# A change to a kernel

A Trainium2 kernel in Tile. Each change is traced through the code before it is run; then its result is given, and at the end why.

## The inputs

From the reference program:

~~~python
D_MODEL = 1024
BATCH = 1
SEQ = 2048
DEPTH = 1
GLA_HEADS = 4
GLA_WIDTH = 512
GLA_DV = GLA_WIDTH // GLA_HEADS
GLA_DK = GLA_DV // 2
GLA_KEY = GLA_HEADS * GLA_DK
GATE_RANK = 16
GATE_NORMALIZER = 16.0
GLA_CHUNK = 64
SG_GROUPS = 4
SG_WIDTH = 512
SG_CH = SG_WIDTH // SG_GROUPS
SG_CHUNK = 128
MIX_WIDTH = GLA_WIDTH + SG_WIDTH
D_FF = -(-8 * D_MODEL // (3 * 256)) * 256
NORM_EPS = 1e-5
W_Q = GLA_KEY
W_K = GLA_KEY
W_V = GLA_WIDTH
W_GLR = GATE_RANK
W_GOUT = GLA_WIDTH
W_SU = SG_WIDTH
W_SV = SG_WIDTH
IN_COLS = W_Q + W_K + W_V + W_GLR + W_GOUT + W_SU + W_SV
SPLITS = (W_Q,
          W_Q + W_K,
          W_Q + W_K + W_V,
          W_Q + W_K + W_V + W_GLR,
          W_Q + W_K + W_V + W_GLR + W_GOUT,
          W_Q + W_K + W_V + W_GLR + W_GOUT + W_SU)
kernel_name = "gla_sgu_parallel_hybrid_block"
_first_inputs = setup_inputs
_narrow_inputs = setup_inputs
~~~

The reference program's inputs, by name, type and shape:

~~~text
x: float32 [1, 2048, 1024]
norm1_w: float32 [1, 1024]
w_in: float32 [1, 1024, 2576]
w_gate_up: float32 [1, 16, 256]
b_gate_up: float32 [1, 256]
gla_norm_w: float32 [1, 128]
sg_ln_w: float32 [1, 4, 128]
sg_ln_b: float32 [1, 4, 128]
sg_w_s: float32 [1, 4, 128, 128]
sg_b_s: float32 [1, 4, 128]
w_out: float32 [1, 1024, 1024]
norm2_w: float32 [1, 1024]
w_ffn_gate: float32 [1, 1024, 2816]
w_ffn_up: float32 [1, 1024, 2816]
w_ffn_down: float32 [1, 2816, 1024]
final_norm_w: float32 [1024]
~~~

## The kernel

This version passes the check below. Lines that stand in the diff are not repeated here, as marked.

~~~python
from contextlib import ExitStack
import concourse.bass as bass
import concourse.tile as tile
from concourse import mybir
from concourse.masks import make_identity
from concourse._compat import with_exitstack
F32 = mybir.dt.float32
F32R = mybir.dt.float32r
I32 = mybir.dt.int32
BF16 = mybir.dt.bfloat16
AF = mybir.ActivationFunctionType
ALU = mybir.AluOpType
P = 128
D = 1024
T = 2048
NB = 512
TT = NB // P
KD = D // P
HEADS = 4
DK = 64
DV = 128
RANK = 16
# ... lines 23 to 29 stand in the diff
def hybrid_block(ctx, tc, x, norm1_w, w_in, w_gate_up, b_gate_up, gla_norm_w, sg_ln_w, sg_ln_b,
                 sg_w_s, sg_b_s, w_out, norm2_w, w_ffn_gate, w_ffn_up, w_ffn_down, final_norm_w, out):
    nc = tc.nc
# ... lines 33 to 43 stand in the diff
    def ps():
# ... lines 45 to 110 stand in the diff
    def load_w(srcs, a, b):
        raw = view(rawp, F32, "raw", a, b)
        o = 0
        for s in srcs:
            nc.sync.dma_start(raw[:, :, o:o + s.shape[2]], s)
            o += s.shape[2]
# ... lines 117 to 124 stand in the diff
        nc.tensor.matmul(o, lhsT=lh, rhs=rl, start=False, stop=False)
        nc.tensor.matmul(o, lhsT=lh, rhs=rh, start=False, stop=last)
    def rsq(dst, ss, n, k):
        nc.vector.tensor_scalar(dst, ss, 1.0 / n, EPS, ALU.mult, ALU.add)
        nc.gpsimd.tensor_tensor(dst, dst, half[:, :k], ALU.pow)
    def row_rstd(src):
        junk = tp.tile([P, D], BF16, name="junk", tag="tp")
        st = sm.tile([P, 2], F32, name="st")
        nc.scalar.activation(junk, src, AF.Square, accum_out=st[:, 0:1])
        rsq(st[:, 1:2], st[:, 0:1], D, 1)
# ... lines 135 to 353 stand in the diff
def kernel(**inputs):
    import numpy as _np
    import concourse.bacc as _bacc
    import concourse.tile as _tile
    from concourse import mybir as _mybir
    from concourse.bass_utils import run_bass_kernel_spmd as _run
    nc = _bacc.Bacc("TRN2", target_bir_lowering=False, num_devices=1)
    arrays, args = {}, []
    for name in _INS:
        a = _np.ascontiguousarray(inputs[name])
        arrays[f"in_{name}_dram"] = a
        args.append(nc.dram_tensor(f"in_{name}_dram", a.shape, _mybir.dt.from_np(a.dtype), kind="ExternalInput").ap())
    for i, (shape, dtype) in enumerate(_OUTS):
        dt = _mybir.dt.from_np(_np.dtype(dtype))
        args.append(nc.dram_tensor(f"out_{i}_dram", shape, dt, kind="ExternalOutput").ap())
    with _tile.TileContext(nc) as tc:
        hybrid_block(tc, *args)
    r = _run(nc, [arrays], core_ids=[0])
    got = tuple(r.results[0][f"out_{i}_dram"] for i in range(len(_OUTS)))
    return got[0]
~~~

## The check

Each version is built for the chip and then run in the instruction-level simulator with its race detector on. The run must end, and the outputs must be finite and agree with the reference within bounds. A version can fail by a data race, a semaphore race, a deadlock, NaN or inf, wrong values, a read of memory that it has not written, or a refusal by the build. The simulator fills memory that was never written with NaN and refuses most reads of bytes that still belong to an earlier tile. Tile gives a tile its slot at its first write; tiles of one tag take their slots in the order in which the code first writes them, while other ready work may be reordered; a deadlock over slots is found when the kernel is built.

## Change 1, to the kernel above

~~~diff
--- before.py
+++ after.py
@@ -23,7 +23,7 @@
 CH = 64
 DFF = 2816
 NF = DFF // P
-FH = NF // 2
+FCH = (8, 8, 6)
 EPS = 1e-5
 C_V, C_GLR, C_GOUT, C_SU, C_SV = 512, 1024, 1040, 1552, 2064
 @with_exitstack
@@ -33,11 +33,10 @@
     x2, o2 = x[0], out[0]
     w_in, w_out, w_g, w_u, w_d = w_in[0], w_out[0], w_ffn_gate[0], w_ffn_up[0], w_ffn_down[0]
     const = ctx.enter_context(tc.tile_pool(name="const", bufs=1))
-    big = ctx.enter_context(tc.tile_pool(name="big", bufs=11))
-    xp = ctx.enter_context(tc.tile_pool(name="xp", bufs=4))
-    gp = ctx.enter_context(tc.tile_pool(name="gp", bufs=1))
-    rawp = ctx.enter_context(tc.tile_pool(name="rawp", bufs=3))
+    big = ctx.enter_context(tc.tile_pool(name="big", bufs=14))
+    rawp = ctx.enter_context(tc.tile_pool(name="rawp", bufs=2))
     wp = ctx.enter_context(tc.tile_pool(name="wp", bufs=4))
+    xsp = ctx.enter_context(tc.tile_pool(name="xsp", bufs=2))
     tp = ctx.enter_context(tc.tile_pool(name="tp", bufs=5))
     sm = ctx.enter_context(tc.tile_pool(name="sm", bufs=4))
     psp = ctx.enter_context(tc.tile_pool(name="psp", bufs=8, space=bass.MemoryType.PSUM))
@@ -45,66 +44,33 @@
         return psp.tile([P, 512], F32, name="ps", tag="ps")
     def bigt(dt, name):
         return big.tile([P, 4, 512], dt, name=name, tag="big")
+    def tpt(name, dt=F32):
+        return tp.tile([P, 512], dt, name=name, tag="tp")
     def f32(ap):
         return ap.bitcast(F32)
+    bg = []
+    def tick():
+        for g in list(bg):
+            if next(g, bg) is bg:
+                bg.remove(g)
+    def finish(g):
+        while g in bg:
+            if next(g, bg) is bg:
+                bg.remove(g)
+    def start(g):
+        bg.append(g)
+        return g
+    half = const.tile([P, 4], F32, name="half")
+    nc.vector.memset(half, -0.5)
     ident = const.tile([P, P], F32, name="ident")
     make_identity(nc, ident)
-    NV = 8 + 8 + 2 + 4
-    vecs = const.tile([NV, P], F32, name="vecs")
-    nc.sync.dma_start(vecs[0:8], norm1_w.rearrange("o (t p) -> (o t) p", p=P))
-    nc.sync.dma_start(vecs[8:16], norm2_w.rearrange("o (t p) -> (o t) p", p=P))
-    nc.sync.dma_start(vecs[16:18], b_gate_up.rearrange("o (t p) -> (o t) p", p=P))
-    nc.sync.dma_start(vecs[18:22], sg_ln_w[0])
-    pv = ps()
-    nc.tensor.transpose(pv[:, :NV], vecs, ident[:NV, :NV])
-    cols = const.tile([P, NV], F32, name="cols")
-    nc.vector.tensor_copy(cols, pv[:, :NV])
-    n1c, n2c, bgc, lnwc = cols[:, 0:8], cols[:, 8:16], cols[:, 16:18], cols[:, 18:22]
-    fw = const.tile([P, D], F32, name="fw")
-    nc.sync.dma_start(fw, final_norm_w.partition_broadcast(P))
-    gnw = const.tile([P, DV], F32, name="gnw")
-    nc.sync.dma_start(gnw, gla_norm_w[0].partition_broadcast(P))
-    wup = const.tile([RANK, 2 * P], F32, name="wup")
-    nc.sync.dma_start(wup, w_gate_up[0])
-    half = const.tile([P, 4], F32, name="half")
-    nc.vector.memset(half, -0.5)
-    zeros = const.tile([P, P], F32, name="zeros")
-    nc.vector.memset(zeros, 0.0)
-    carry = const.tile([P, NB // CH, CH], F32, name="carry")
-    nc.vector.memset(carry, 1.0)
-    nc.vector.memset(carry[:, :, 0:1], 0.0)
-    ones = const.tile([P, P], F32, name="ones")
-    nc.vector.memset(ones, 1.0)
-    keep = const.tile([P, P], F32, name="keep")
-    nc.gpsimd.affine_select(keep, ones, [[1, P]], ALU.is_ge, 0.0, base=0, channel_multiplier=-1)
-    nc.vector.memset(keep[0:CH, CH:P], 0.0)
-    keep_i = keep.bitcast(I32)
-    wsT = const.tile([P, 4, P], F32, name="wsT")
-    sgb = const.tile([P, 4, P], F32, name="sgb")
-    lnb_bc = tp.tile([P, 4, P], F32, name="lnb_bc", tag="tp")
-    bs_bc = tp.tile([1, 4, P], F32, name="bs_bc", tag="tp")
-    nc.sync.dma_start(lnb_bc, sg_ln_b[0].partition_broadcast(P))
-    nc.sync.dma_start(bs_bc, sg_b_s[0].unsqueeze(0))
-    for g in range(4):
-        wraw = tp.tile([P, 512], F32, name="wraw", tag="tp")
-        nc.sync.dma_start(wraw[:, :P], sg_w_s[0, g])
-        nc.gpsimd.affine_select(wraw[:, P:2 * P], wraw[:, :P], [[-1, P]], ALU.is_ge, 0.0, base=0, channel_multiplier=1)
-        pw = ps()
-        nc.tensor.transpose(pw[:, :P], wraw[:, P:2 * P], ident)
-        nc.vector.tensor_copy(wsT[:, g, :], pw[:, :P])
-        pb = ps()
-        nc.tensor.matmul(pb[:, :P], lhsT=lnb_bc[:, g, :], rhs=wsT[:, g, :], start=True, stop=False)
-        nc.tensor.matmul(pb[:, :P], lhsT=ones[0:1, :], rhs=bs_bc[:, g, :], start=False, stop=True)
-        nc.vector.tensor_copy(sgb[:, g, :], pb[:, :P])
-    state = const.tile([P, 2, DV], F32, name="state0")
-    nc.vector.memset(state, 0.0)
-    def split(hi, lo, src, scale=None):
-        if scale is None:
-            nc.scalar.copy(hi, src)
-            nc.vector.tensor_tensor(lo, src, f32(hi), ALU.subtract)
-        else:
-            nc.scalar.activation(hi, src, AF.Copy, scale=scale)
-            nc.vector.scalar_tensor_tensor(lo, src, scale, f32(hi), ALU.mult, ALU.subtract)
+    def row_const(w, n, name):
+        t = const.tile([P, n], F32, name=name)
+        nc.sync.dma_start(t, w.partition_broadcast(P))
+        return t
+    def split(hi, lo, src):
+        nc.scalar.copy(hi, src)
+        nc.vector.tensor_tensor(lo, src, f32(hi), ALU.subtract)
     def view(pool, dt, name, a, b):
         t = pool.tile([P, 1024], dt, name=name, tag=name)
         return t[:, :a * b].rearrange("p (a b) -> p a b", b=b)
@@ -117,8 +83,6 @@
         hi, lo = view(wp, F32R, "whi", a, b), view(wp, F32R, "wlo", a, b)
         split(hi, lo, raw)
         return hi, lo
-    def stat_w(w, c0):
-        return load_w([w[:, c0:c0 + P].rearrange("(k p) c -> p k c", p=P)], KD, P)
     def mm3(o, l, r, first, last):
         (lh, ll), (rh, rl) = l, r
         nc.tensor.matmul(o, lhsT=ll, rhs=rh, start=first, stop=False)
@@ -135,219 +99,367 @@
         return st[:, 1:2]
     class Act:
         def __init__(self, nk, name):
+            self.nk = nk
             n = (nk + 3) // 4
             self.hi = [bigt(F32R, f"{name}h{i}") for i in range(n)]
             self.lo = [bigt(F32R, f"{name}l{i}") for i in range(n)]
         def __call__(self, k, a=0, b=NB):
             return self.hi[k // 4][:, k % 4, a:b], self.lo[k // 4][:, k % 4, a:b]
-    def norm_T(xs_src, wcol, name):
-        xs = [bigt(F32, f"{name}xs{i}") for i in range(2)]
-        xv = [xs[t // 2].rearrange("p a b -> p (a b)")[:, (t % 2) * D:(t % 2 + 1) * D] for t in range(TT)]
+        def put(self, i, t, src):
+            s = slice(t * P, (t + 1) * P)
+            split(self.hi[i][:, :, s], self.lo[i][:, :, s], src.rearrange("p (a b) -> p a b", b=P))
+    def row_tiles(u):
+        return [u[t // 2].rearrange("p a b -> p (a b)")[:, (t % 2) * D:(t % 2 + 1) * D] for t in range(TT)]
+    def norm_prep(src, w):
+        xs = xsp.tile([P, D], F32, name="xs")
+        nc.vector.scalar_tensor_tensor(xs, src, row_rstd(src), w, ALU.mult, ALU.mult)
+        return xs
+    def norm_put(res, t, xs):
+        for i in range(2):
+            pt = ps()
+            for k in range(4):
+                nc.tensor.transpose(pt[:, k * P:(k + 1) * P], xs[:, (4 * i + k) * P:(4 * i + k + 1) * P], ident)
+            res.put(i, t, pt)
+    def dma_x(blk):
+        hx = row_tiles([bigt(F32, f"hx{i}") for i in range(2)])
         for t in range(TT):
-            r = row_rstd(xs_src[t])
-            nc.vector.tensor_scalar(xv[t], xs_src[t], r, None, ALU.mult)
-        res = Act(KD, name)
-        for k in range(KD):
-            pt = ps()
+            r = blk * NB + t * P
+            nc.sync.dma_start(hx[t], x2[r:r + P, :])
+        return hx
+    def norm1(hx, nT):
+        xs = norm_prep(hx[0], n1w)
+        for t in range(TT):
+            nxt = norm_prep(hx[t + 1], n1w) if t + 1 < TT else None
+            yield
+            norm_put(nT, t, xs)
+            xs = nxt
+    def tok_group(w, col_list, act, ks=2, order=None, outer=False, done=None):
+        n = sum(c for _, c in col_list)
+        order = order or list(range(0, act.nk, ks))
+        acc = [None] * TT
+        def load(k0):
+            kk = min(ks, act.nk - k0)
+            return load_w([w[k0 * P:(k0 + kk) * P, c0:c0 + c].rearrange("(k p) c -> p k c", p=P) for c0, c in col_list], kk, n)
+        def products(t, k0, hi, lo):
+            if acc[t] is None:
+                acc[t] = ps()
+            for j in range(hi.shape[1]):
+                mm3(acc[t][:, :n], act(k0 + j, t * P, (t + 1) * P), (hi[:, j, :], lo[:, j, :]),
+                    k0 == order[0] and j == 0, k0 == order[-1] and j == hi.shape[1] - 1)
+        if outer:
+            ws = [load(k0) for k0 in order]
             for t in range(TT):
-                nc.tensor.transpose(pt[:, t * P:(t + 1) * P], xv[t][:, k * P:(k + 1) * P], ident)
-            h, l = res(k)
-            split(h, l, pt, scale=wcol[:, k:k + 1])
-        return res
+                for k0, (hi, lo) in zip(order, ws):
+                    products(t, k0, hi, lo)
+                done(t, acc[t])
+                tick()
+        else:
+            for k0 in order:
+                hi, lo = load(k0)
+                for t in range(TT):
+                    products(t, k0, hi, lo)
+                    if k0 == order[-1]:
+                        done(t, acc[t])
+                tick()
+    def col_load(w, c0):
+        return [load_w([w[k0 * P:(k0 + 4) * P, c0:c0 + 2 * P].rearrange("(k p) c -> p k c", p=P)], 4, 2 * P) for k0 in (0, 4)]
+    def col_pair(ws, act, a=0, b=NB):
+        acc = [ps(), ps()]
+        for i, (hi, lo) in enumerate(ws):
+            for k in range(4):
+                for c in range(2):
+                    cs = slice(c * P, (c + 1) * P)
+                    mm3(acc[c][:, :b - a], (hi[:, k, cs], lo[:, k, cs]), act(4 * i + k, a, b), i + k == 0, i == 1 and k == 3)
+            tick()
+        return acc
+    hx = dma_x(0)
+    n1w = row_const(norm1_w[0], D, "n1w")
+    nT = Act(KD, "nT")
+    for _ in norm1(hx, nT):
+        pass
+    n2w = row_const(norm2_w[0], D, "n2w")
+    fw = row_const(final_norm_w, D, "fw")
+    gnw = row_const(gla_norm_w[0], DV, "gnw")
+    carry = const.tile([P, NB // CH, CH], F32, name="carry")
+    nc.vector.memset(carry, 1.0)
+    nc.vector.memset(carry[:, :, 0:1], 0.0)
+    ones = const.tile([P, P], F32, name="ones")
+    nc.vector.memset(ones, 1.0)
+    keep = const.tile([P, P], F32, name="keep")
+    nc.gpsimd.affine_select(keep, ones, [[1, P]], ALU.is_ge, 0.0, base=0, channel_multiplier=-1)
+    nc.vector.memset(keep[0:CH, CH:P], 0.0)
+    keep_i = keep.bitcast(I32)
+    state = const.tile([P, 2, DV], F32, name="state0")
+    nc.vector.memset(state, 0.0)
+    LR = 96
+    wup = const.tile([LR, 2 * P], F32R, name="wup")
+    glr = const.tile([P, 2, LR], F32, name="glr")
+    wsT = const.tile([P, 4, P], F32, name="wsT")
+    sgb = const.tile([P, 4, P], F32, name="sgb")
+    cols = const.tile([P, 6], F32, name="cols")
+    bgc, lnwc = cols[:, 0:2], cols[:, 2:6]
+    def constants():
+        nc.gpsimd.memset(glr, 0.0)
+        wraw = tpt("wupraw")
+        nc.gpsimd.memset(wraw[:LR, :2 * P], 0.0)
+        for r in range(3):
+            nc.sync.dma_start(wraw[32 * r:32 * r + RANK, :2 * P], w_gate_up[0])
+        nc.scalar.copy(wup, wraw[:LR, :2 * P])
+        nc.vector.tensor_tensor(wup[64:LR], wraw[64:LR, :2 * P], f32(wup[64:LR]), ALU.subtract)
+        vecs = sm.tile([6, P], F32, name="vecs", bufs=1)
+        nc.sync.dma_start(vecs[0:2], b_gate_up.rearrange("o (t p) -> (o t) p", p=P))
+        nc.sync.dma_start(vecs[2:6], sg_ln_w[0])
+        lnb_bc = tp.tile([P, 4, P], F32, name="lnb_bc", tag="tp")
+        bs_bc = tp.tile([1, 4, P], F32, name="bs_bc", tag="tp")
+        nc.sync.dma_start(lnb_bc, sg_ln_b[0].partition_broadcast(P))
+        nc.sync.dma_start(bs_bc, sg_b_s[0].unsqueeze(0))
+        raws = []
+        for i in range(2):
+            wraw = tpt("wraw").rearrange("p (a b) -> p a b", b=P)
+            for j in range(2):
+                nc.sync.dma_start(wraw[:, 2 * j], sg_w_s[0, 2 * i + j])
+                nc.gpsimd.affine_select(wraw[:, 2 * j + 1], wraw[:, 2 * j], [[-1, P]], ALU.is_ge, 0.0, base=0, channel_multiplier=1)
+                raws.append(wraw[:, 2 * j + 1])
+        yield
+        pv = ps()
+        nc.tensor.transpose(pv[:, :6], vecs, ident[:6, :6])
+        nc.vector.tensor_copy(cols, pv[:, :6])
+        pw = ps()
+        for g in range(4):
+            nc.tensor.transpose(pw[:, g * P:(g + 1) * P], raws[g], ident)
+        nc.vector.tensor_copy(wsT, pw.rearrange("p (a b) -> p a b", b=P))
+        yield
+        pb = ps()
+        for g in range(4):
+            o = pb[:, g * P:(g + 1) * P]
+            nc.tensor.matmul(o, lhsT=lnb_bc[:, g, :], rhs=wsT[:, g, :], start=True, stop=False)
+            nc.tensor.matmul(o, lhsT=ones[0:1, :], rhs=bs_bc[:, g, :], start=False, stop=True)
+        nc.vector.tensor_copy(sgb, pb.rearrange("p (a b) -> p a b", b=P))
+    start(constants())
     for blk in range(T // NB):
-        r0 = blk * NB
-        hx = []
-        for t in range(TT):
-            xt = xp.tile([P, D], F32, name="xt", tag="xt")
-            nc.sync.dma_start(xt, x2[r0 + t * P:r0 + (t + 1) * P, :])
-            hx.append(xt)
-        nT = norm_T(hx, n1c, "nT")
-        def tok_group(cols_list, nk=KD, w=w_in, act=nT, ks=2):
-            n = sum(c for _, c in cols_list)
-            acc = [ps() for _ in range(TT)]
-            for k0 in range(0, nk, ks):
-                kk = min(ks, nk - k0)
-                hi, lo = load_w([w[k0 * P:(k0 + kk) * P, c0:c0 + c].rearrange("(k p) c -> p k c", p=P) for c0, c in cols_list], kk, n)
-                for j in range(kk):
-                    k = k0 + j
-                    for t in range(TT):
-                        mm3(acc[t][:, :n], act(k, t * P, (t + 1) * P), (hi[:, j, :], lo[:, j, :]), k == 0, k == nk - 1)
-            return acc
-        def col_tile(w, c0, act):
-            hi, lo = stat_w(w, c0)
-            acc = ps()
-            for k in range(KD):
-                mm3(acc, (hi[:, k, :], lo[:, k, :]), act(k), k == 0, k == KD - 1)
-            return acc
         sv = bigt(F32, "sv")
-        glrT = tp.tile([P, 512], F32, name="glrT", tag="tp")
-        acc = tok_group([(C_SV, 256), (C_GLR, RANK)])
-        pg = ps()
-        for t in range(TT):
-            glr = sm.tile([P, RANK], F32, name="glr")
-            nc.vector.tensor_copy(glr, acc[t][:, 256:256 + RANK])
-            nc.scalar.activation(sv[:, t, 0:256], acc[t][:, 0:256], AF.Gelu)
-            nc.tensor.transpose(pg[:RANK, t * P:(t + 1) * P], glr, ident)
-        nc.vector.tensor_copy(glrT[:RANK], pg[:RANK])
-        eb = gp.tile([P, 2, NB], F32, name="eb")
-        ei = gp.tile([P, 2, NB], F32, name="ei")
-        ee = gp.tile([P, 2, NB], F32, name="ee")
-        dec = gp.tile([P, 2, NB // CH], F32, name="dec", bufs=2)
+        glrT = tp.tile([LR, NB], F32R, name="glrT", tag="tp")
+        def first_done(t, acc):
+            g = glr[:, t % 2]
+            hi = sm.tile([P, RANK], F32R, name="glrhi")
+            nc.scalar.copy(hi, acc[:, 256:256 + RANK])
+            nc.vector.tensor_copy(g[:, 0:RANK], f32(hi))
+            nc.vector.tensor_copy(g[:, 64:64 + RANK], f32(hi))
+            nc.vector.tensor_tensor(g[:, 32:32 + RANK], acc[:, 256:256 + RANK], f32(hi), ALU.subtract)
+            nc.scalar.activation(sv[:, t, 0:256], acc[:, 0:256], AF.Gelu)
+            start(glr_put(t, g))
+        def glr_put(t, g):
+            yield
+            pg = ps()
+            nc.tensor.transpose(pg[:LR, :P], g, ident)
+            nc.vector.tensor_copy(glrT[:, t * P:(t + 1) * P], pg[:LR, :P])
+        tok_group(w_in, [(C_SV, 256), (C_GLR, RANK)], nT, ks=3, outer=True, done=first_done)
+        eu = bigt(F32, "eu")
+        eu2 = bigt(F32, "eu2")
+        eb, ei, ee = eu[:, 0:2], eu[:, 2:4], eu2[:, 0:2]
+        kend = eu2[:, 2:4].rearrange("p a (c b) -> p (a c) b", b=2 * P).rearrange("p t (a b) -> p t a b", b=P)
+        dec = sm.tile([P, 2, NB // CH], F32, name="dec", bufs=2)
+        def decay():
+            yield
+            pks = [ps(), ps()]
+            for p in range(2):
+                nc.tensor.matmul(pks[p], lhsT=wup[:, p * P:(p + 1) * P], rhs=glrT, start=True, stop=True)
+            for p in range(2):
+                pk = pks[p]
+                b = bgc[:, p:p + 1]
+                ab, la, bc = tpt("ab"), tpt("la"), tpt("bc")
+                nc.scalar.activation(ab, pk, AF.Abs, bias=b)
+                nc.vector.tensor_scalar(la, pk, b, 0.0, ALU.add, ALU.min)
+                nc.scalar.activation(ab, ab, AF.Exp, scale=-1.0)
+                nc.scalar.activation(ab, ab, AF.Ln, bias=1.0)
+                nc.vector.tensor_tensor(la, la, ab, ALU.subtract)
+                nc.vector.tensor_tensor_scan(bc, carry.rearrange("p c t -> p (c t)"), la, 0.0, ALU.mult, ALU.add)
+                bc3 = bc.rearrange("p (c t) -> p c t", t=CH)
+                nc.vector.tensor_tensor(la.rearrange("p (c t) -> p c t", t=CH), bc3[:, :, CH - 1:CH].to_broadcast([P, NB // CH, CH]), bc3, ALU.subtract)
+                nc.scalar.activation(eb[:, p, :], bc, AF.Exp, scale=1.0 / 16.0)
+                nc.scalar.activation(ei[:, p, :], bc, AF.Exp, scale=-1.0 / 16.0)
+                nc.scalar.activation(ee[:, p, :], la, AF.Exp, scale=1.0 / 16.0)
+                nc.vector.tensor_copy(dec[:, p, :], eb[:, p, :].rearrange("p (c t) -> p c t", t=CH)[:, :, CH - 1])
+        g_dec = start(decay())
+        ak = col_pair(col_load(w_in, 256), nT)
+        finish(g_dec)
         for p in range(2):
-            pk = ps()
-            nc.tensor.matmul(pk, lhsT=wup[:, p * P:(p + 1) * P], rhs=glrT[:RANK], start=True, stop=True)
-            b = bgc[:, p:p + 1]
-            ab = tp.tile([P, 512], F32, name="ab", tag="tp")
-            la = tp.tile([P, 512], F32, name="la", tag="tp")
-            bc = tp.tile([P, 512], F32, name="bc", tag="tp")
-            nc.scalar.activation(ab, pk, AF.Abs, bias=b)
-            nc.vector.tensor_scalar(la, pk, b, 0.0, ALU.add, ALU.min)
-            nc.scalar.activation(ab, ab, AF.Exp, scale=-1.0)
-            nc.scalar.activation(ab, ab, AF.Ln, bias=1.0)
-            nc.vector.tensor_tensor(la, la, ab, ALU.subtract)
-            nc.vector.tensor_tensor_scan(bc, carry.rearrange("p c t -> p (c t)"), la, 0.0, ALU.mult, ALU.add)
-            bc3 = bc.rearrange("p (c t) -> p c t", t=CH)
-            nc.vector.tensor_tensor(la.rearrange("p (c t) -> p c t", t=CH), bc3[:, :, CH - 1:CH].to_broadcast([P, NB // CH, CH]), bc3, ALU.subtract)
-            nc.scalar.activation(eb[:, p, :], bc, AF.Exp, scale=1.0 / 16.0)
-            nc.scalar.activation(ei[:, p, :], bc, AF.Exp, scale=-1.0 / 16.0)
-            nc.scalar.activation(ee[:, p, :], la, AF.Exp, scale=1.0 / 16.0)
-            nc.vector.tensor_copy(dec[:, p, :], eb[:, p, :].rearrange("p (c t) -> p c t", t=CH)[:, :, CH - 1])
+            nc.vector.tensor_tensor(ei[:, p, :], ak[p], ei[:, p, :], ALU.mult)
+            nc.vector.tensor_tensor(ee[:, p, :], ak[p], ee[:, p, :], ALU.mult)
+        aq = col_pair(col_load(w_in, 0), nT)
         for p in range(2):
-            acc = col_tile(w_in, 256 + p * P, nT)
-            nc.vector.tensor_tensor(ei[:, p, :], acc, ei[:, p, :], ALU.mult)
-            nc.vector.tensor_tensor(ee[:, p, :], acc, ee[:, p, :], ALU.mult)
-        for p in range(2):
-            acc = col_tile(w_in, p * P, nT)
-            nc.vector.scalar_tensor_tensor(eb[:, p, :], acc, DK ** -0.5, eb[:, p, :], ALU.mult, ALU.mult)
+            nc.vector.scalar_tensor_tensor(eb[:, p, :], aq[p], DK ** -0.5, eb[:, p, :], ALU.mult, ALU.mult)
         qd, kinv = eb, ei
-        kend = gp.tile([P, TT, 2, P], F32, name="kend")
-        for t in range(TT):
-            pt = ps()
-            for p in range(2):
-                nc.tensor.transpose(pt[:, p * P:(p + 1) * P], ee[:, p, t * P:(t + 1) * P], ident)
-            nc.vector.tensor_copy(kend[:, t], pt[:, :2 * P].rearrange("p (a b) -> p a b", b=P))
         v = bigt(F32, "v")
-        acc = tok_group([(C_V, 512)])
-        for t in range(TT):
-            nc.scalar.copy(v[:, t, :], acc[t])
+        def kend_put():
+            for t in range(TT):
+                pt = ps()
+                for p in range(2):
+                    nc.tensor.transpose(pt[:, p * P:(p + 1) * P], ee[:, p, t * P:(t + 1) * P], ident)
+                nc.vector.tensor_copy(kend[:, t], pt[:, :2 * P].rearrange("p (a b) -> p a b", b=P))
+                yield
+        g_kend = start(kend_put())
+        tok_group(w_in, [(C_V, 512)], nT, done=lambda t, acc: nc.scalar.copy(v[:, t, :], acc))
+        finish(g_kend)
         states = []
-        scs = []
-        for t in range(TT):
-            pu = [ps(), ps()]
-            for c in range(2):
-                rows = slice(c * CH, (c + 1) * CH)
+        scu = bigt(F32, "scu")
+        scs = [scu[:, t].rearrange("p (h a b) -> p h a b", a=2, b=P) for t in range(TT)]
+        nc.gpsimd.memset(scu, 0.0)
+        def chunks(state):
+            for t in range(TT):
+                pu = [ps(), ps()]
+                for c in range(2):
+                    rows = slice(c * CH, (c + 1) * CH)
+                    for h in range(HEADS):
+                        p, hh = h // 2, h % 2
+                        nc.tensor.matmul(pu[c][hh * DK:(hh + 1) * DK, p * DV:(p + 1) * DV],
+                                         lhsT=kend[rows, t, p, hh * DK:(hh + 1) * DK],
+                                         rhs=v[rows, t, h * DV:(h + 1) * DV], start=True, stop=True)
+                for c in range(2):
+                    states.append(state)
+                    new = sm.tile([P, 2, DV], F32, name="state", tag="state", bufs=2 * TT + 1)
+                    for p in range(2):
+                        nc.vector.scalar_tensor_tensor(new[:, p, :], state[:, p, :], dec[:, p, 2 * t + c:2 * t + c + 1],
+                                                       pu[c][:, p * DV:(p + 1) * DV], ALU.mult, ALU.add)
+                    state = new
+                for hh in range(2):
+                    pq = ps()
+                    for p in range(2):
+                        nc.tensor.matmul(pq[:, p * P:(p + 1) * P],
+                                         lhsT=kinv[hh * DK:(hh + 1) * DK, p, t * P:(t + 1) * P],
+                                         rhs=qd[hh * DK:(hh + 1) * DK, p, t * P:(t + 1) * P], start=True, stop=True)
+                    nc.vector.copy_predicated(scs[t][:, hh], keep_i.unsqueeze(1).to_broadcast([P, 2, P]),
+                                              pq[:, :2 * P].rearrange("p (a b) -> p a b", b=P))
+                yield
+            states.append(state)
+        g_chunks = start(chunks(state))
+        tok_group(w_in, [(C_SV + 256, 256)], nT, ks=4,
+                  done=lambda t, acc: nc.scalar.activation(sv[:, t, 256:512], acc[:, :256], AF.Gelu))
+        def sv_norm():
+            for t in range(TT):
+                st = sm.tile([P, 4, 6], F32, name="bst")
+                mv = sm.tile([P, 4, 2], F32, name="mv")
+                rs = sm.tile([P, 4], F32, name="rs")
+                for g in range(4):
+                    nc.vector.bn_stats(st[:, g, :], sv[:, t, g * P:(g + 1) * P])
+                    nc.vector.bn_aggr(mv[:, g, :], st[:, g, :])
+                rsq(rs, mv[:, :, 1], 1, 4)
+                for g in range(4):
+                    sl = sv[:, t, g * P:(g + 1) * P]
+                    nc.vector.tensor_scalar(sl, sl, mv[:, g, 0:1], rs[:, g:g + 1], ALU.subtract, ALU.mult)
+                yield
+        g_svn = start(sv_norm())
+        gw = bigt(F32, "gw")
+        def gate_done(t, acc):
+            nc.scalar.activation(gw[:, t, :], acc, AF.Silu)
+            g3 = gw[:, t, :].rearrange("p (h e) -> p h e", e=DV)
+            nc.gpsimd.tensor_tensor(g3, g3, gnw.unsqueeze(1).to_broadcast([P, HEADS, DV]), ALU.mult)
+        tok_group(w_in, [(C_GOUT, 512)], nT, done=gate_done)
+        finish(g_chunks)
+        finish(g_svn)
+        state = states.pop()
+        mixT = Act(KD, "mixT")
+        def attend():
+            om = None
+            for t in range(TT + 1):
+                if om is not None:
+                    pt = ps()
+                    for h in range(HEADS):
+                        nc.tensor.transpose(pt[:, h * P:(h + 1) * P], om[:, h * DV:(h + 1) * DV], ident)
+                    mixT.put(0, t - 1, pt)
+                if t == TT:
+                    break
+                ss = sm.tile([P, HEADS], F32, name="ss")
+                om, sq = tpt("om"), tpt("sq")
+                pos = [ps(), ps()]
+                for hh in range(2):
+                    for p in range(2):
+                        h = 2 * p + hh
+                        o = pos[hh][:, p * DV:(p + 1) * DV]
+                        nc.tensor.matmul(o, lhsT=scs[t][:, hh, p, :], rhs=v[:, t, h * DV:(h + 1) * DV], start=True, stop=False)
+                        for c in range(2):
+                            nc.tensor.matmul(o[c * CH:(c + 1) * CH],
+                                             lhsT=qd[hh * DK:(hh + 1) * DK, p, t * P + c * CH:t * P + (c + 1) * CH],
+                                             rhs=states[2 * t + c][hh * DK:(hh + 1) * DK, p, :], start=False, stop=True)
                 for h in range(HEADS):
                     p, hh = h // 2, h % 2
-                    nc.tensor.matmul(pu[c][hh * DK:(hh + 1) * DK, p * DV:(p + 1) * DV],
-                                     lhsT=kend[rows, t, p, hh * DK:(hh + 1) * DK],
-                                     rhs=v[rows, t, h * DV:(h + 1) * DV], start=True, stop=True)
+                    nc.scalar.activation(sq[:, :DV], pos[hh][:, p * DV:(p + 1) * DV], AF.Square, accum_out=ss[:, h:h + 1])
+                rsq(ss, ss, DV, HEADS)
+                for h in range(HEADS):
+                    p, hh = h // 2, h % 2
+                    nc.vector.scalar_tensor_tensor(om[:, h * DV:(h + 1) * DV], pos[hh][:, p * DV:(p + 1) * DV], ss[:, h:h + 1],
+                                                   gw[:, t, h * DV:(h + 1) * DV], ALU.mult, ALU.mult)
+                yield
+                yield
+        g_att = start(attend())
+        def gate_pair(i, acc):
+            sus = []
             for c in range(2):
-                states.append(state)
-                new = sm.tile([P, 2, DV], F32, name="state", tag="state", bufs=2 * TT + 1)
-                for p in range(2):
-                    nc.vector.scalar_tensor_tensor(new[:, p, :], state[:, p, :], dec[:, p, 2 * t + c:2 * t + c + 1],
-                                                   pu[c][:, p * DV:(p + 1) * DV], ALU.mult, ALU.add)
-                state = new
-            sc = tp.tile([P, 2, 2, P], F32, name="sc", tag="sc", bufs=4)
-            nc.gpsimd.memset(sc, 0.0)
-            for hh in range(2):
-                pq = ps()
-                for p in range(2):
-                    nc.tensor.matmul(pq[:, p * P:(p + 1) * P],
-                                     lhsT=kinv[hh * DK:(hh + 1) * DK, p, t * P:(t + 1) * P],
-                                     rhs=qd[hh * DK:(hh + 1) * DK, p, t * P:(t + 1) * P], start=True, stop=True)
-                nc.vector.copy_predicated(sc[:, hh], keep_i.unsqueeze(1).to_broadcast([P, 2, P]),
-                                          pq[:, :2 * P].rearrange("p (a b) -> p a b", b=P))
-            scs.append(sc)
-        gw = bigt(F32, "gw")
-        acc = tok_group([(C_GOUT, 512)])
-        for t in range(TT):
-            nc.scalar.activation(gw[:, t, :], acc[t], AF.Silu)
-            g3 = gw[:, t, :].rearrange("p (h e) -> p h e", e=DV)
-            nc.gpsimd.tensor_tensor(g3, g3, gnw.unsqueeze(1).to_broadcast([P, HEADS, DV]), ALU.mult)
-        mixT = Act(KD, "mixT")
-        for t in range(TT):
-            sc = scs[t]
-            ss = sm.tile([P, HEADS], F32, name="ss")
-            om = tp.tile([P, 512], F32, name="om", tag="tp")
-            sq = tp.tile([P, DV], F32, name="sq", tag="tp")
-            pos = [ps(), ps()]
-            for hh in range(2):
-                for p in range(2):
-                    h = 2 * p + hh
-                    o = pos[hh][:, p * DV:(p + 1) * DV]
-                    nc.tensor.matmul(o, lhsT=sc[:, hh, p, :], rhs=v[:, t, h * DV:(h + 1) * DV], start=True, stop=False)
+                su = tpt("su")
+                nc.scalar.activation(su, acc[c], AF.Gelu)
+                sus.append(su)
+            for c in range(2):
+                g = 2 * i + c
+                pm = ps()
+                for t in range(TT):
+                    nc.tensor.matmul(pm[:, t * P:(t + 1) * P], lhsT=sv[:, t, g * P:(g + 1) * P], rhs=wsT[:, g, :], start=True, stop=True)
+                mx = tpt("mx")
+                nc.vector.scalar_tensor_tensor(mx.rearrange("p (t i) -> p t i", i=P), pm.rearrange("p (t i) -> p t i", i=P),
+                                               lnwc[:, g:g + 1], sgb[:, g, :].unsqueeze(1).to_broadcast([P, TT, P]), ALU.mult, ALU.add)
+                nc.vector.tensor_tensor(mx, mx, sus[c], ALU.mult)
+                h, l = mixT(4 + g)
+                split(h, l, mx)
+        for i in range(2):
+            gate_pair(i, col_pair(col_load(w_in, C_SU + i * 2 * P), nT))
+        n2T = Act(KD, "n2T")
+        def residual(dh, acc, t):
+            sl = hx[t][:, dh * 512:(dh + 1) * 512]
+            nc.vector.tensor_tensor(sl, acc, sl, ALU.add)
+        def norm2_put(t, xs):
+            yield
+            norm_put(n2T, t, xs)
+        def out_done(t, acc):
+            residual(1, acc, t)
+            start(norm2_put(t, norm_prep(hx[t], n2w)))
+        tok_group(w_out, [(0, 512)], mixT, order=[4, 6, 0, 2], done=lambda t, acc: residual(0, acc, t))
+        finish(g_att)
+        tok_group(w_out, [(512, 512)], mixT, outer=True, done=out_done)
+        f0 = 0
+        for nf in FCH:
+            last = f0 + nf == NF
+            act = Act(nf, "act")
+            if last and blk + 1 < T // NB:
+                hx_next = dma_x(blk + 1)
+            for f in range(0, nf, 2):
+                c0 = (f0 + f) * P
+                parts = ((0, 256), (256, 512)) if f0 + f == 0 else ((0, 512),)
+                wg, wu = col_load(w_g, c0), col_load(w_u, c0)
+                for a, b in parts:
+                    pg = col_pair(wg, n2T, a, b)
+                    sg = [tpt("sg"), tpt("sg")]
                     for c in range(2):
-                        nc.tensor.matmul(o[c * CH:(c + 1) * CH],
-                                         lhsT=qd[hh * DK:(hh + 1) * DK, p, t * P + c * CH:t * P + (c + 1) * CH],
-                                         rhs=states[2 * t + c][hh * DK:(hh + 1) * DK, p, :], start=False, stop=True)
-            for h in range(HEADS):
-                p, hh = h // 2, h % 2
-                nc.scalar.activation(sq, pos[hh][:, p * DV:(p + 1) * DV], AF.Square, accum_out=ss[:, h:h + 1])
-            rsq(ss, ss, DV, HEADS)
-            for h in range(HEADS):
-                p, hh = h // 2, h % 2
-                nc.vector.scalar_tensor_tensor(om[:, h * DV:(h + 1) * DV], pos[hh][:, p * DV:(p + 1) * DV], ss[:, h:h + 1],
-                                               gw[:, t, h * DV:(h + 1) * DV], ALU.mult, ALU.mult)
-            pt = ps()
-            for h in range(HEADS):
-                nc.tensor.transpose(pt[:, h * P:(h + 1) * P], om[:, h * DV:(h + 1) * DV], ident)
-            split(mixT.hi[0][:, :, t * P:(t + 1) * P], mixT.lo[0][:, :, t * P:(t + 1) * P],
-                  pt.rearrange("p (a b) -> p a b", b=P))
-        acc = tok_group([(C_SV + 256, 256)], ks=4)
-        for t in range(TT):
-            nc.scalar.activation(sv[:, t, 256:512], acc[t][:, :256], AF.Gelu)
-        for t in range(TT):
-            st = sm.tile([P, 4, 6], F32, name="bst")
-            mv = sm.tile([P, 4, 2], F32, name="mv")
-            rs = sm.tile([P, 4], F32, name="rs")
-            for g in range(4):
-                nc.vector.bn_stats(st[:, g, :], sv[:, t, g * P:(g + 1) * P])
-                nc.vector.bn_aggr(mv[:, g, :], st[:, g, :])
-            rsq(rs, mv[:, :, 1], 1, 4)
-            for g in range(4):
-                sl = sv[:, t, g * P:(g + 1) * P]
-                nc.vector.tensor_scalar(sl, sl, mv[:, g, 0:1], rs[:, g:g + 1], ALU.subtract, ALU.mult)
-        for g in range(4):
-            acc = col_tile(w_in, C_SU + g * P, nT)
-            su = tp.tile([P, 512], F32, name="su", tag="tp")
-            nc.scalar.activation(su, acc, AF.Gelu)
-            pm = ps()
-            for t in range(TT):
-                nc.tensor.matmul(pm[:, t * P:(t + 1) * P], lhsT=sv[:, t, g * P:(g + 1) * P], rhs=wsT[:, g, :], start=True, stop=True)
-            mx = tp.tile([P, 512], F32, name="mx", tag="tp")
-            nc.vector.scalar_tensor_tensor(mx.rearrange("p (t i) -> p t i", i=P), pm.rearrange("p (t i) -> p t i", i=P),
-                                           lnwc[:, g:g + 1], sgb[:, g, :].unsqueeze(1).to_broadcast([P, TT, P]), ALU.mult, ALU.add)
-            nc.vector.tensor_tensor(mx, mx, su, ALU.mult)
-            h, l = mixT(4 + g)
-            split(h, l, mx)
-        for dh in range(2):
-            acc = tok_group([(dh * 512, 512)], w=w_out, act=mixT)
-            for t in range(TT):
-                sl = hx[t][:, dh * 512:(dh + 1) * 512]
-                nc.vector.tensor_tensor(sl, acc[t], sl, ALU.add)
-        n2T = norm_T(hx, n2c, "n2T")
-        for fh in range(2):
-            act = Act(FH, "act")
-            for f in range(FH):
-                c0 = (fh * FH + f) * P
-                pg = col_tile(w_g, c0, n2T)
-                sg = tp.tile([P, 512], F32, name="sg", tag="tp")
-                nc.scalar.activation(sg, pg, AF.Silu)
-                pu = col_tile(w_u, c0, n2T)
-                nc.vector.tensor_tensor(sg, pu, sg, ALU.mult)
-                h, l = act(f)
-                split(h, l, sg)
-            wdh = w_d[fh * FH * P:(fh + 1) * FH * P, :]
-            for dh in range(2):
-                acc = tok_group([(dh * 512, 512)], nk=FH, w=wdh, act=act)
-                for t in range(TT):
-                    sl = hx[t][:, dh * 512:(dh + 1) * 512]
-                    nc.vector.tensor_tensor(sl, acc[t], sl, ALU.add)
-        for t in range(TT):
-            r = row_rstd(hx[t])
-            nc.vector.scalar_tensor_tensor(hx[t], hx[t], r, fw, ALU.mult, ALU.mult)
-            nc.sync.dma_start(o2[r0 + t * P:r0 + (t + 1) * P, :], hx[t])
+                        nc.scalar.activation(sg[c][:, :b - a], pg[c][:, :b - a], AF.Silu)
+                    pu = col_pair(wu, n2T, a, b)
+                    for c in range(2):
+                        nc.vector.tensor_tensor(sg[c][:, :b - a], pu[c][:, :b - a], sg[c][:, :b - a], ALU.mult)
+                        h, l = act(f + c, a, b)
+                        split(h, l, sg[c][:, :b - a])
+            if last and blk + 1 < T // NB:
+                nT_next = Act(KD, "nT")
+                g_n1 = start(norm1(hx_next, nT_next))
+            wdh = w_d[f0 * P:(f0 + nf) * P, :]
+            tok_group(wdh, [(0, 512)], act, done=lambda t, acc: residual(0, acc, t))
+            def down_done(t, acc):
+                residual(1, acc, t)
+                if last:
+                    nc.vector.scalar_tensor_tensor(hx[t], hx[t], row_rstd(hx[t]), fw, ALU.mult, ALU.mult)
+                    r = blk * NB + t * P
+                    nc.sync.dma_start(o2[r:r + P, :], hx[t])
+            tok_group(wdh, [(512, 512)], act, outer=last, done=down_done)
+            f0 += nf
+        if blk + 1 < T // NB:
+            finish(g_n1)
+            hx, nT = hx_next, nT_next
 _INS = ['x', 'norm1_w', 'w_in', 'w_gate_up', 'b_gate_up', 'gla_norm_w', 'sg_ln_w', 'sg_ln_b', 'sg_w_s', 'sg_b_s',
         'w_out', 'norm2_w', 'w_ffn_gate', 'w_ffn_up', 'w_ffn_down', 'final_norm_w']
 _OUTS = [((1, 2048, 1024), 'float32')]
~~~

### Trace

1. Hunks in diff order.
 - Constants: `FH` becomes `FCH = (8, 8, 6)`.
 - Pools: `big` 14 slots, `rawp` 2, `xsp` new, `xp` and `gp` gone. `eb`, `ei`, `ee`, `kend` and the score tiles move into `big`.
 - Helpers: `bg`, `tick`, `finish`, `start` for Python generators. `split` loses its scale.
 - Constants setup: the norm weights become row tiles. The gate-up weight becomes a 96-row `wup` with a `glr` staging tile. Part of the setup moves into `constants()`.
 - Projections: `tok_group` gains `order`, `outer` and `done`. `col_load` and `col_pair` replace `col_tile`.
 - Block body: `glr_put`, `decay`, `kend_put`, `chunks`, `sv_norm`, `attend`, `norm2_put` and `norm1` run as generators.
 - FFN: three chunks, with the next block's input and norm begun in the last chunk.

2. Space, in bytes per partition.
 - `big` 14 × 8192 = 114688. `rawp` 8192. `wp` two tags × 4 × 4096 = 32768. `xsp` 8192. `tp` 5 × 2048 = 10240. Sum 174080.
 - `const`: half 32, ident 512, three rows 12288, gnw 512, carry 2048, ones 512, keep 512, state0 1024, wup 1024, glr 768, wsT 2048, sgb 2048, cols 32. Sum 23360.
 - `sm`: state 9 × 1024 = 9216, vecs 512, glrhi 256, dec 128, bst 384, and st, mv, rs, ss 128 each. Sum 11008.
 - Total 208448 against about 208 KiB. It fits by about 4,400.

3. Weight views. `view` holds 1024 elements. ks=3 with 272 columns is 816, ks=2 with 512 is 1024, and 4 × 256 is 1024. Live `whi` tiles: the outer `w_out` group holds 4, and `wg` plus `wu` holds 4. Four slots suffice.

4. `big` slots. Before `mixT`, the live tiles are hx 2, nT 4, sv, eu, v, scu, gw = 11, since `eu2` has ended by `finish(g_chunks)`. Gate pair 0 writes `mixT` hi[1] and lo[1], giving 13. Does the later first write of hi[0] and lo[0] exceed 14? It happens at the tick after the i=0 half of the second `col_pair`, where nT hi[0] and lo[0] have had their last read, so 13 are live. Even with `gw` and `eu2` both counted, the number is 12. In the last FFN chunk it is hx 2, n2T 4, act 4, hx_next 2 = 12, and n2T ends before `nT_next`. No slot cycle.

5. `tp` and `xsp`. In `constants`, lnb_bc, bs_bc and two wraw remain after wupraw is consumed, and `glrT` comes after the raws are transposed. In a gate pair, om, two su and mx are 4. `norm2_put` keeps at most two `xs`: prep of t+1, then put of t. These counts close within 5 and 2.

6. The first group. `start(constants())` only appends, and block 0's norm loop calls no `tick`. The first `tick` therefore follows `done(0, ...)`. `first_done(0)` writes `g[:, 0:RANK]`, `g[:, 32:...]` and `g[:, 64:...]` of `glr[:, 0]`. Only then does the tick enter `constants()`, whose first line is `nc.gpsimd.memset(glr, 0.0)`. Does anything rewrite slot 0 before its transpose? `glr_put(0)` yields in that tick and transposes in the tick after t=1, while t=2 rewrites slot 0 later still. Tokens 0 to 127 of block 0 thus get a zero low-rank gate input. This is ordered by code, so it is no race but a wrong value, visible only in the output.

7. `decay`. `glr_put(3)` is still pending when `g_dec` starts. The first `col_pair` tick runs it ahead of `decay`, which only yields there. The second tick runs the gate matmuls, with all four `glrT` columns written. `wup` and `cols` come from earlier `constants` steps. This closes, apart from step 6.

8. `wup` algebra: rows 0 and 32 hold rounded weights and row 64 the residue, while `glrT` rows hold hi, lo, hi. The product is hi·hi + lo·hi + hi·lo. The unused rows are zero through both memsets. It closes.

9. `attend` against the output projection. Is every `mixT` column written before `tok_group(w_out, ..., order=[4, 6, 0, 2])` reads it?
 - The generator yields twice per t and puts tile t-1 at the head of trip t. Next 1 and 2 serve t=0. Next 3 runs `mixT.put(0, 0, pt)`. Next 5 puts tile 1, next 7 puts tile 2, next 9 puts tile 3.
 - After `g_att = start(attend())`, each of two `col_pair` calls ticks twice, giving nexts 1 to 4.
 - In the `w_out` group: after k0=4, next 5, and after k0=6, next 6.
 - At k0=0 the line `products(t, k0, hi, lo)` reads `act(0, t * P, (t + 1) * P)` for t=0..3. Tiles 0 and 1 exist. Tile 2, columns 256 to 383 of `mixT.hi[0]` and `lo[0]`, is put only at next 7, which is the tick after this iteration. Tile 3 is put at next 9.

10. Could `finish(g_att)` cover it? It stands after that `tok_group` call. The ticks after k0=0 and k0=2 give nexts 7 and 8, so tile 3 is missing even at k0=2. No other generator writes those columns: `gate_pair` writes only `mixT(4 + g)`, which is hi[1] and lo[1]. Tile tracks accesses in traced order, so a read issued before the write gets no dependency on it, and the later put is merely held behind the read. The Trainium skill does not say what unwritten SBUF contains. The simulator's stated rule is NaN or refusal.

11. Which bytes are these? In block 0 the `mixT` hi[0] and lo[0] tiles take free slots. Columns 256 to 511 of them are either never written in the run or hold a previous tile's bytes (eu2 or nT). Both are reads of data that this tile has not written.

12. Remaining places. `n2T` tile 3 is pending after the outer group. The first FFN pair uses columns 0 to 255, and its first tick puts tile 3 before the (256, 512) part. `hx` for block 1 is written before `norm1` reads it, and `finish(g_n1)` stands before the swap. In `chunks`, in written order, PSUM holds four accumulators plus two `pu`, 6 of 8, and both `pu` have had their last read before the first `pq` is written. These close.

13. Two faults, both independent of schedule. The overwritten `glr` slot gives finite wrong gates and would show only in a comparison at the end. The projection reads the t=2 and t=3 columns of `mixT` before `attend` writes them, in block 0 already, and stops the run earlier. The cause is the unwritten read. The expected failure is that read at k0=0, t=2.

Verdict before the run: it reads memory that it has not written, or goes out of bounds (chance of passing: 3 in 100).

### Result

The version read memory that it had not written, or went out of bounds.

~~~text
RuntimeError: Attempt to read data for sbuf tensor mixTl0_1133 (id: 136) accessed memory that's potentially conflicting with
  - nTl0_96 (line 46, id: 13)
~~~

## Trying a fix

Steps 9 to 11 found this: `mixTl0_1133` (id 136) is `mixT.lo[0]`, whose unwritten columns still hold `nTl0_96` (id 13, line 46). A repair must finish `attend` within six ticks, without an earlier `mixT` put. Step 6's late `glr` memset is mended too.

~~~diff
--- before.py
+++ after.py
@@ -199,6 +199,6 @@
     cols = const.tile([P, 6], F32, name="cols")
     bgc, lnwc = cols[:, 0:2], cols[:, 2:6]
+    nc.gpsimd.memset(glr, 0.0)
     def constants():
-        nc.gpsimd.memset(glr, 0.0)
         wraw = tpt("wupraw")
         nc.gpsimd.memset(wraw[:LR, :2 * P], 0.0)
@@ -391,5 +391,6 @@
                                                    gw[:, t, h * DV:(h + 1) * DV], ALU.mult, ALU.mult)
                 yield
-                yield
+                if t == 0:
+                    yield
         g_att = start(attend())
         def gate_pair(i, acc):
~~~

Puts of tiles 0 to 3 now fall at nexts 3, 4, 5 and 6, all before `k0=0`. The first put stays at next 3, so the `big` count is unchanged at 13. Next 4 now holds two `acc`, one `pt` and two `pos`, 5 of 8 PSUM slots. The memset precedes every `glr` write. A fault hidden behind the early stop remains the main risk. Chance of passing: 82 in 100.

The patched version passed the check.

The run confirms the patched version as a whole in the simulator; it was not run on a chip. The `yield` edit cures the early read but gives up the idle advance between later tiles. The memset hunk was not tested alone. "A repair must finish `attend` within six ticks" is too strong: `finish(g_att)` ahead of the reading group would also trace the puts first. The patch still depends on tick counts.

## Why change 1 failed

The deciding rule has two halves. By the code, a generator's writes are traced only when it is advanced. By Tile's tracking, a read is ordered only behind writes traced earlier. The refusal rule is the check's. Before the change, plain loops filled all of `mixT` ahead of the `w_out` groups: one over `t` for `hi[0]` and `lo[0]`, one over `g` for `hi[1]` and `lo[1]`.

A chip would compute wrong values (inferred, not run): in the first `w_out` group the program multiplies leftover bytes, for `lo[0]` those of `nTl0`, into `w_out` for tokens 256 to 511 of the block, as no dependency holds the read behind the put.

The trace in hindsight. The forecast was right. Step 9 decided it, by counting advances against `order=[4, 6, 0, 2]`; step 10 ruled out `finish(g_att)`. The result settles step 11's doubt (never written, `eu2` or `nT`) for `lo[0]` only; the message does not name the slot of `hi[0]`. Step 6's second fault, `nc.gpsimd.memset(glr, 0.0)` erasing slot 0 before its transpose, holds in the code, but no run shows it. The patched version lacks it, because the memset is moved ahead of `constants()`.

To carry over. When work is moved into generators advanced by ticks, number the advances and check that each write is traced before the reads that need it, with no clearing of those bytes traced in between. A `finish` placed after the reading group protects nothing in that group.
